# A change to a kernel

A Trainium2 kernel in raw Bass. Each change is traced through the code before it is run; then its result is given, and at the end why.

## The inputs

From the reference program:

~~~python
D_MODEL = 1024
BATCH = 1
SEQ = 512
DEPTH = 1
DEC_BATCH = 8
DEC_SEQ = 8
PAST_LEN = 4096
PAGE_SIZE = 128
M_HEADS = 4
M_DK = D_MODEL // 8
M_DV = D_MODEL // M_HEADS
G_HEADS = 4
G_DK = D_MODEL // 8
G_DV = D_MODEL // G_HEADS
G_RANK = 16
G_TAU = 16.0
D_FF = 2688
CONV_W = 3
PLE_DIM = 256
CHUNK = 64
EPS = 1e-6
MQK_W = M_HEADS * M_DK
MV_W = M_HEADS * M_DV
GK_W = G_HEADS * G_DK
GV_W = G_HEADS * G_DV
IN_SIZES = [MQK_W, MQK_W, MV_W, M_HEADS, M_HEADS, MV_W,
            GK_W, GK_W, GV_W, G_RANK, GV_W,
            D_MODEL, D_MODEL]
N_IN = sum(IN_SIZES)
SPLIT_IDX = [int(v) for v in np.cumsum(IN_SIZES)[:-1]]
kernel_name = "mlstm_gla_gated_hybrid_step"
_drawn_inputs = setup_inputs
def setup_inputs(seed: int = 0) -> dict:
    key = jax.random.key(seed)
    ks = iter(jax.random.split(key, 40))
    def nrm(shape, scale):
        return jax.random.normal(next(ks), shape, jnp.float32) * scale
    def gain(shape):
        return 1.0 + nrm(shape, 0.05)
    d = {}
    d['x_prompt'] = nrm((BATCH, SEQ, D_MODEL), 1.0)
    d['x_sample'] = nrm((DEC_BATCH, DEC_SEQ, D_MODEL), 1.0)
    d['state_mlstm_C'] = nrm((DEPTH, DEC_BATCH, M_HEADS, M_DK, M_DV), 0.05)
    d['state_mlstm_n'] = nrm((DEPTH, DEC_BATCH, M_HEADS, M_DK), 0.5)
    d['state_mlstm_m'] = nrm((DEPTH, DEC_BATCH, M_HEADS), 1.0)
    d['state_gla_S'] = nrm((DEPTH, DEC_BATCH, G_HEADS, G_DK, G_DV), 0.1)
    d['state_ffn_conv'] = nrm((DEPTH, DEC_BATCH, CONV_W - 1, D_FF), 1.0)
    d['p_prompt'] = nrm((DEPTH, BATCH, SEQ, PLE_DIM), 1.0)
    d['p_sample'] = nrm((DEPTH, DEC_BATCH, DEC_SEQ, PLE_DIM), 1.0)
    d['norm_mix_g'] = gain((DEPTH, D_MODEL))
    d['w_in'] = nrm((DEPTH, D_MODEL, N_IN), D_MODEL ** -0.5)
    d['b_mi'] = nrm((DEPTH, M_HEADS), 0.1)
    d['b_mf'] = jnp.linspace(3.0, 6.0, M_HEADS, dtype=jnp.float32)[None, :] + nrm((DEPTH, M_HEADS), 0.1)
    d['g_mnorm'] = gain((DEPTH, MV_W))
    d['w_lr2'] = nrm((DEPTH, G_RANK, GK_W), G_RANK ** -0.5)
    d['b_lr2'] = nrm((DEPTH, GK_W), 0.1)
    d['g_gnorm'] = gain((DEPTH, GV_W))
    d['w_pa'] = nrm((DEPTH, MV_W, D_MODEL), MV_W ** -0.5)
    d['w_pb'] = nrm((DEPTH, GV_W, D_MODEL), GV_W ** -0.5)
    d['w_o'] = nrm((DEPTH, D_MODEL, D_MODEL), 0.5 * D_MODEL ** -0.5)
    d['norm_ffn_g'] = gain((DEPTH, D_MODEL))
    d['w_up'] = nrm((DEPTH, D_MODEL, 2 * D_FF), D_MODEL ** -0.5)
    d['conv_w'] = nrm((DEPTH, CONV_W, D_FF), CONV_W ** -0.5)
    d['conv_b'] = nrm((DEPTH, D_FF), 0.02)
    d['w_down'] = nrm((DEPTH, D_FF, D_MODEL), 0.5 * D_FF ** -0.5)
    d['norm_ple_g'] = gain((DEPTH, D_MODEL))
    d['w_ple_gate'] = nrm((DEPTH, D_MODEL, D_MODEL), D_MODEL ** -0.5)
    d['w_ple_proj'] = nrm((DEPTH, PLE_DIM, D_MODEL), 0.5 * PLE_DIM ** -0.5)
    d['final_norm_g'] = gain((D_MODEL,))
    return d
def setup_inputs(seed=0):
    import zlib
    import numpy as np
    out = dict(_drawn_inputs(seed))
    spreads = {}
    factors = {'g_mnorm': 7.476, 'g_gnorm': 6.989, 'conv_b': 8.0, 'norm_ple_g': 133.857}
    for name, (base, spread) in spreads.items():
        noise = np.random.default_rng([zlib.crc32(name.encode()), seed]).standard_normal(out[name].shape)
        drawn = base * np.exp(spread * noise) if base else spread * noise
        out[name] = __import__('jax').numpy.asarray(drawn.astype(out[name].dtype))
    for name, factor in factors.items():
        out[name] = (out[name] * factor).astype(out[name].dtype)
    return out
~~~

## The kernel

This version passes the check below. Parts that the changes do not touch are left out, as marked.

~~~python
from contextlib import ExitStack
import numpy as np
import concourse.bass as bass
from concourse import mybir
F32 = mybir.dt.float32
F32R = mybir.dt.float32r
I8 = mybir.dt.int8
ALU = mybir.AluOpType
ACT = mybir.ActivationFunctionType
P = 128
D = 1024
KT = D // P
TP, NB, LS = 512, 8, 8
TS = NB * LS
T = TP + TS
HALF = T // 2
QT = 32
EARLY = 6
H = 4
DK, DV = 128, 256
L = 128
NC = TP // L
FF = 2688
FT = FF // P
PLE = 256
PK = PLE // P
RANK = 16
TAU = 16.0
EPS = 1e-6
NY_POOL = 3
NGT = 4
WARM_PRODUCTS = 15
IDLE_PRODUCTS = 7
V_BY_VECTOR = {"mv": (1, 3), "gv": (0, 1, 3)}
UW = 2048
NORM_MIX, NORM_M, NORM_G, NORM_FFN, NORM_PLE, NORM_OUT = range(6)
PROMPT_LEVELS = [16, 8, 4, 2, 1, 64, 32]
SAMPLE_LEVELS = [4, 2, 1]
ZMO, ZGG, ZGA, ZGB = 0, 8, 16, 24
def chunk_span(c):
    return (c * L, L) if c < NC else (TP, TS)
def plan():
    units = [("mq", i) for i in range(2)] + [("mk", i) for i in range(2)] + [("mv", i) for i in range(4)]
    units += [("gq", i) for i in range(2)] + [("gk", i) for i in range(2)] + [("gv", i) for i in range(4)]
    units += [(n, i) for n in ("mo", "gg", "ga", "gb") for i in range(4)]
    units += [(n, i) for n in ("pa", "pb", "wo") for i in range(4)]
    units += [("up", i) for i in range(FT)] + [("down", i) for i in range(2 * KT)]
    units += [("pproj", 0)] + [("pgate", i) for i in range(6)]
    at = {x: n for n, x in enumerate(units)}
    sched = [("norm_in",)]
    def lo(u):
        if u >= 1 and u + 1 < len(units) and units[u + 1] != ("pgate", 4):
            sched.append(("lo", u + 1))
    def unit(kind, i, after=None, before=()):
        u = at[(kind, i)]
        sched.append(("unit", u))
        late = {"mv": 1, "gv": 1, "up": -1, "down": -1, "pproj": 4, "pgate": -1}.get(kind, 0)
        halves = kind == "pgate" and u + 1 < len(units) and units[u + 1] != ("pgate", 4)
        if late < 0 and kind != "pgate":
            lo(u)
        sched.extend(before)
        for n in range(2 if kind == "pgate" else len(tiles_of(kind, i))):
            sched.append(("tile", u, n))
            if halves and n == 0:
                sched.append(("lo_half", u + 1, 0))
            ahead = n == late and (kind, i) in (("gb", 3), ("pa", 3))
            if ahead:
                lo(u)
            sched.extend((after or {}).get(n, ()))
            if n == late and not ahead:
                lo(u)
    def units_of(kind, n, after):
        for i in range(n):
            unit(kind, i, {0: after.get(2 * i, ()), 1: after.get(2 * i + 1, ())})
    unit("mq", 0)
    sched += [("misc",), ("rsum", 0), ("lo", 1), ("rspread", 0), ("misc_scale",)]
    unit("mq", 1, {0: [("both",)], 1: [("rows", 0)]})
    units_of("mk", 2, {0: [("rows", 1)], 1: [("rows", 2)], 3: [("rows", 3)]})
    unit("mv", 0, {h: [("la", h)] for h in range(H)})
    unit("mv", 1, {0: [("la_exp",)], 1: [("m1", NC)], 2: [("la_ln",)], 4: [("la_min",)]})
    unit("mv", 2, {0: [("hpre", "m", 0)], 2: [("hout", "m", 0)], 3: [("hk", "m", 0, 0)]})
    unit("mv", 3, {0: [("hk", "m", 0, 1)], 2: [("m1", 0)], 4: [("hk", "m", 0, 2)]})
    units_of("gq", 2, {0: [("hk", "m", 0, 3), ("m2", 0), ("m1", 1)],
                       1: [("m2", 1), ("tnorm", "m", 0), ("m1", 2), ("sload", 1)],
                       2: [("m2", 2), ("m1", 3)], 3: [("m2", 3), ("tnorm", "m", 1), ("la_scan", 0)]})
    units_of("gk", 2, {0: [("hpre", "m", 1), ("la_scan", 1)], 1: [("hout", "m", 1), ("la_scan", 2), ("tnorm", "m", 2)],
                       2: [("hk", "m", 1, 0), ("la_scan", 3)], 3: [("hk", "m", 1, 1)]})
    def lpre(c, g):
        return [("lsub", c, g), ("lmul", c, g)]
    def gpre(c):
        return [("gpre", c), ("lsub", c, 0), ("gmul", c), ("lmul", c, 0)]
    chain = {}
    for c in range(NC):
        chain[4 * c] = [("gkt", c), ("lev", c, 0), *lpre(c, 1)]
        chain[4 * c + 1] = [("lev", c, 1), *lpre(c, 2), *([("tnorm", "g", c - 1)] if c else [])]
        chain[4 * c + 2] = [("lev", c, 2), *lpre(c, 3)]
        chain[4 * c + 3] = [("lev", c, 3), ("gout", c), *gpre(c + 1)]
    chain[4 * NC] = [("gkt", NC), ("lev", NC, 0), *lpre(NC, 1), ("sload", 2)]
    chain[4 * NC + 1] = [("lev", NC, 1), ("gload",)]
    unit("gv", 0, {0: [("hk", "m", 1, 2)], 2: [("hk", "m", 1, 3)]})
    unit("gv", 1, {0: [("tn_a", "m", 3)], 2: [("tn_b", "m", 3)]})
    unit("gv", 2, {0: gpre(0)[:2], 2: gpre(0)[2:]})
    unit("gv", 3, {0: chain[0], 3: chain[1]})
    units_of("mo", 4, {n: chain[n + 2] for n in range(KT)})
    units_of("gg", 4, {n: chain[n + 2 + KT] for n in range(KT)})
    units_of("ga", 4, {0: [("hpre", "g", 0)], 1: [("hout", "g", 0), ("tnorm", "m", NC)],
                       2: [("hk", "g", 0, 0)], 3: [("hk", "g", 0, 1), ("tnorm", "g", NC - 1)],
                       4: [("hk", "g", 0, 2)], 5: [("hk", "g", 0, 3), ("bt", "m", 0)],
                       6: [("sload", 3), ("bt", "m", 1), ("bt", "m", 2)], 7: [("hpre", "g", 1), ("bt", "m", 3)]})
    units_of("gb", 4, {0: [("hout", "g", 1)], 1: [("hk", "g", 1, 0)], 2: [("hk", "g", 1, 1), ("tnorm", "g", NC)],
                       3: [("hk", "g", 1, 2)], 4: [("hk", "g", 1, 3)], 5: [("bt", "m", 4), ("bt", "m", 5)],
                       6: [("bt", "m", 6), ("bt", "m", 7)]})
    units_of("pa", 4, {0: [("bt", "g", 0)], 1: [("bt", "g", 1), ("bt", "g", 2)],
                       **{n: [("bt", "g", n + 1)] for n in range(2, KT - 1)}})
    units_of("pb", 4, {})
    units_of("wo", 4, {})
    for i in range(FT):
        unit("up", i, before=(("rsum", 1), ("rspread", 1)) if i == 0 else ())
    for i in range(2 * KT):
        unit("down", i)
    unit("pproj", 0, {KT - 2: [("rsum", 2)]}, )
    out = {11: [("rsum", 3)], 12: [("rroot", 3)], 13: [("rspread", 3), ("yout", 0)], 14: [("yout", 1), ("yout", 2)],
           15: [("yout", n) for n in range(3, 5)]}
    for i in range(4):
        unit("pgate", i, {n: out.get(2 * i + n, ()) for n in range(2)}, before=(("rspread", 2),) if i == 0 else ())
    for i in (2, 3):
        for n in (2, 3):
            g = 2 * i + n + 2
            sched.append(("tile", at[("pgate", i)], n))
            sched.extend(out.get(g, ()))
        if i == 2:
            sched.append(("split", at[("pgate", 4)]))
    for i in (4, 5):
        unit("pgate", i, {n: out.get(2 * i + 4 + n, ()) for n in range(2)})
    sched += [("rsum", 4), ("rspread", 4)]
    return units, sched
MID = {("mq", 1, 0): {4: ("rspread", 0)},
       ("up", 0, 0): {KT - 1: ("rsum", 1)}, ("up", 0, 1): {4: ("rspread", 1)},
       ("pgate", 0, 0): {KT: ("rspread", 2)}}
SPANS = [(2 * L, T), (0, 2 * L)]
X_PIECES = [(0, 1), (1, 2), (2, 4), (4, 6), (6, 8)]
SECOND_HALF = {1: 1, 3: 2, 5: 3, 13: 5}
PLE_ORDER = [(0, n) for n in range(KT)] + [(1, (n + 4) % KT) for n in range(KT)]
def chunks_of(n):
    return {3: (2, 3, 4), 4: (0, 1)}.get(n, tuple(range(NC + 1)))
def levels_of(c, g):
    return (PROMPT_LEVELS if c < NC else SAMPLE_LEVELS)[2 * g:2 * g + 2]
def tiles_of(kind, i):
    if kind in ("mv", "gv"):
        return [(kind, (i, c)) for c in range(NC + 1)]
    if kind == "up":
# ... lines 152 to 154 left out
    if kind == "pproj":
        return [("pproj", n) for n in range(KT)]
    if kind == "pgate":
        return [("pgate", g) for g in {0: (0, 1), 1: (2, 3), 2: (4, 5, 8, 9), 3: (6, 7, 10, 11),
                                       4: (12, 13), 5: (14, 15)}[i]]
    return [(kind, 2 * i), (kind, 2 * i + 1)]
def aux_jobs(stage):
    if stage[0] in ("rsum", "gkt"):
        return 1 + (stage[0] == "gkt")
    if stage[0] in ("rspread", "bt", "la", "misc"):
        return 1 if stage == ("rspread", 3) else 2
    if stage[0] == "rows":
        return 3 if stage[1] == 3 else 0
    if stage[0] == "m1":
        return 4
    if stage[0] in ("m2", "gout"):
        return 2 * H
    if stage[0] == "lev":
        return len(levels_of(*stage[1:]))
    if stage[0] in ("hout", "hk"):
        return 1 if stage[0] == "hout" else 4
    return 0
def build(nc, ins, outs):
    units, sched = plan()
    tile_at, job_at, nt, nj = {}, {}, 0, 0
    bank_of, use_of, bank0 = [], [], 0
    tiles_until = {}
    for s in sched:
        if s[0] == "unit":
            tile_at[s] = nt
        elif s[0] == "tile":
            tile_at[s] = nt
            nt += 1
            tiles_until[s[1]] = nt
        job_at[s] = nj
        n = aux_jobs(s)
        for k in range(n):
            bank_of.append(3 - k if s == ("rspread", 0) else k if s[0] == "m1" else (bank0 + k) % 4)
            use_of.append(bank_of.count(bank_of[-1]))
        bank0 += n
        nj += n
    zs = nc.dram_tensor("gate_scratch", [32, P, T], F32).ap()
    hs = nc.dram_tensor("residual_scratch", [KT, P, T], F32).ap()
    with ExitStack() as ctx:
        base = 16512
        where = [base]
        def at(name, shape, dt, offset):
            return nc.alloc_sbuf_tensor_at(name, shape, dt, offset=offset)
        def put(name, shape, dt=F32):
            n = int(np.prod(shape[1:])) * (1 if dt == I8 else 4)
            t = at(name, shape, dt, where[0])
            where[0] += (n + 31) // 32 * 32
            return t
# ... lines 208 to 210 left out
        NMASK = where[0]
# ... lines 212 to 225 left out
        CONVST = where[0]
# ... lines 227 to 231 left out
        X = where[0]
# ... lines 233 to 235 left out
        VM = X + 36864
        vm = at("vm", [P, NC + 1, H, DV + 1], F32, VM)
        xT = at("xT", fm, F32, VM)
        VG = VM + 20576
# ... lines 240 to 247 left out
        QM = VG + 20480
# ... lines 249 to 260 left out
        QG = QM + 18432
        la_x = at("la_x", [P, H, T], F32, QG)
        la_z = at("la_z", [P, H, T], F32, QG + 9216)
        gq = at("gq", [P, H, T], F32, QG)
# ... lines 265 to 268 left out
        ST = QG + 18432
        st = [at(f"st{i}", [P, NB, DV + 1], F32, ST + 8224 * i) for i in range(2)]
# ... lines 271 to 280 left out
        QB = G0 + 8192
# ... lines 282 to 287 left out
        MK = QB + 6400 + 1056
# ... lines 289 to 293 left out
        SM = MK + 6912
# ... lines 295 to 318 left out
        FS = X + 36864 + 2 * FT * T * 4
        GW = 2 + TP + NB * (2 + LS)
# ... lines 321 to 340 left out
        ps = ctx.enter_context(nc.psum_tensor("ps", [P, 2, 2, 512], F32))
        aux = ctx.enter_context(nc.psum_tensor("aux", [P, 4, 512], F32))
        def sem(name):
            return ctx.enter_context(nc.semaphore(name))
        def sems(name, n):
            return [sem(f"{name}{i}") for i in range(n)]
        raw_in = sems("raw_in", 2)
# ... lines 348 to 358 left out
        tile_ready = sem("tile_ready")
        tile_free = sems("tile_free", 2)
        aux_ready = sem("aux_ready")
        aux_free = sems("aux_free", 4)
        const_in = sem("const_in")
        convst_in = sem("convst_in")
        both_ready = sem("both_ready")
        ident_in = sem("ident_in")
        gains_in = sem("gains_in")
        x_in = sems("x_in", len(X_PIECES))
        dve_step = sem("dve_step")
        act_step = sem("act_step")
# ... lines 371 to 391 left out
        p_pre = sem("p_pre")
        p_exp = sem("p_exp")
        qt_ready = sem("qt_ready")
        kt_ready = sem("kt_ready")
        at_ready = sem("at_ready")
        attd_ready = sem("attd_ready")
        gat_ready = sem("gat_ready")
        c_ready = sem("c_ready")
        s_ready = sem("s_ready")
        kv_go = sem("kv_go")
        kv_hi = sem("kv_hi")
        blk_ready = sem("blk_ready")
        st_in = sems("st_in", 2)
        st_n = sem("st_n")
        st_new = sem("st_new")
        st_out = [sems(f"st_out{e}_", 2) for e in range(2)]
        cp_out = sem("cp_out")
        out_done = sem("out_done")
        h_out = sem("h_out")
        la_abs = sem("la_abs")
        la_ln = sem("la_ln")
        cum_ready = sem("cum_ready")
        g_go = sem("g_go")
        eb_ready = sem("eb_ready")
        kd_sub = sem("kd_sub")
        kd_exp = sem("kd_exp")
        kf_ready = sem("kf_ready")
        xl_sub = sem("xl_sub")
        xl_exp = sem("xl_exp")
        xl_ready = sem("xl_ready")
        stg_full = sem("stg_full")
        stg_out = sems("stg_out", 2)
        tn_pre = sem("tn_pre")
        tn_root = sem("tn_root")
        tn_done = sem("tn_done")
        gt_in = sems("gt_in", NGT)
        gt_sig = sem("gt_sig")
        gt_used = sem("gt_used")
# ... lines 430 to 435 left out
        mg_lo = sem("mg_lo")
        xr_in = sems("xr_in", 2)
        h_pre = sem("h_pre")
        c_hi = sem("c_hi")
        c_lo = sem("c_lo")
        hs_out = sems("hs_out", 2)
        ff_g = sem("ff_g")
        ff_cv = sem("ff_cv")
# ... lines 444 to 465 left out
        def two(ap):
            return ap.rearrange("p (a b) -> p a b", a=2)
        def tile(t):
            return ps[:, t % 2, :, 0:HALF]
        def bcast(ap, n, where_):
            shape = list(ap.shape)
            return ap.unsqueeze(where_).broadcast_to(shape[:where_] + [n] + shape[where_:])
        def f32(ap):
            return ap.bitcast(F32)
        def pair_no(which, p):
            return 2 * (which == "g") + p
        ST_LOADED = [16, 80, 96, 160]
        def hm_of(x, k):
            return x[k // 4][:, k % 4, :]
        def both_of(k):
            x, k0 = both[0 if k < 4 else 1 if k < 6 else 2]
            return x[:, k - k0, :]
        def half_of(e):
            return slice(TS * e, TS * (e + 1))
        def quarter_of(e):
            return slice(QT * e, QT * (e + 1))
# ... lines 487 to 497 left out
        def m1_no(c):
            return (c + 1) % (NC + 1)
        def pair_of(which):
            return (qt_s, ktok_s, att_s, kh_s, v2_s) if which == "m" else (qt, ktok, att, kh, v2)
        def xl_buffer(c, g, n):
            return (xl01[:, 0], xl01[:, 1], xl2[:, 0], xl3[:, 0])[2 * (g % 2) + n]
        @block.sync
        def _(sp):
            sp.dma_start(gains[:, :, :], ins["gains"]).then_inc(gains_in, 16)
            for u, (kind, i) in enumerate(units):
# ... lines 508 to 525 left out
                else:
                    src = {"pa": "w_pa", "pb": "w_pb", "wo": "w_o", "up": "w_up", "pproj": "w_pproj",
                           "pgate": "w_pgate", "down": "w_down"}.get(kind, "w_in")
                    if src == "w_in":
# ... lines 530 to 532 left out
                        if u == 1:
                            sp.dma_start(ident[:, :], ins["ident"]).then_inc(ident_in, 16)
                            for n, dst in (("cmask", cmaskf[:, :, :]), ("nmask", nmask[:, :, :]),
                                           ("sel", sel[:, :, :]), ("bmask", bmask[:, :]), ("convw", convw[:, :, :]),
                                           ("convb", convb[:, :]), ("blr", blr[:, :]), ("bgate", bgate[:, :]),
                                           ("m0", m0[:, :]), ("wlr", wlr[:, :]), ("nst", nst[:, :, :])):
                                sp.dma_start(dst, ins[n]).then_inc(const_in, 16)
                    elif kind == "down":
                        a, b = (0, 11 * P) if i % 2 == 0 else (11 * P, FF)
                        sp.dma_start(wraw[:, s, 0:b - a], ins["w_down"][i // 2, :, a:b]).then_inc(raw_in[s], 16)
                    else:
                        sp.dma_start(wraw[:, s, :], ins[src][i % 4 if kind == "pgate" else i, :, :]).then_inc(raw_in[s], 16)
            for g, (a, n) in enumerate(PLE_ORDER[:KT + NY_POOL]):
                sp.wait_ge(yp_ready if a else y_ready, g - a * KT + 1)
                lo, hi = SPANS[a]
                sp.dma_start(outs["yT"][:, n, lo:hi], yt[:, n, lo:hi]).then_inc(y_out, 16)
        NCONST = 11 * 16
        def raw_count(u):
            return 16 * (u // 2 + 1)
        def width(u):
            kind, i = units[u]
            if kind == "down":
                return 11 * P if i % 2 == 0 else 10 * P
            return UW
        def used(eng, u):
            kind, i = units[u]
            if kind == "down" and i % 2 == 0:
                eng.wait_ge(half_done, i // 2 + 1)
            else:
                eng.wait_ge(tile_ready, tiles_until[u])
        @block.gpsimd
        def _(pool):
            pool.wait_ge(rs_ready, 5)
            lo, hi = SPANS[1]
            for k, (_, n) in enumerate(PLE_ORDER[KT:KT + NY_POOL]):
                pool.wait_ge(y_pre, k + 1)
                nc.gpsimd.tensor_tensor(yt[:, n, lo:hi], yt[:, n, lo:hi], rsv[:, lo:hi], ALU.mult)\
                    .then_inc(yp_ready, 1)
        @block.tensor
        def _(pe):
            def bank(j):
                if use_of[j] > 1:
                    pe.wait_ge(aux_free[bank_of[j]], use_of[j] - 1)
                return aux[:, bank_of[j], :]
            def slot(t):
                if t >= 2:
                    pe.wait_ge(tile_free[t % 2], t // 2)
            def rsum(n):
                if n == 4:
                    for _ in range(IDLE_PRODUCTS):
# ... lines 583 to 593 left out
                mm.then_inc(aux_ready, 1)
            def rspread(n):
                pe.wait_ge(rs_diag, n + 1)
                j, d = job_at[("rspread", n)], vrs if n else sq[:, 1]
# ... lines 598 to 611 left out
            def rows_of(x):
                return lambda k: x[:, k, :]
            def mid_stage(s):
                (rsum if s[0] == "rsum" else rspread)(s[1])
            def product(t, blocks, hi, lo, s, start=True, stop=True, ready=None, mid={}, low_part=None):
                for n, (col, k) in enumerate(blocks):
                    if n in mid:
                        mid_stage(mid[n])
                    if ready:
                        for q, before in ready:
                            pe.wait_ge(q, before + k + 1)
                    first, last = start and n == 0, stop and n == len(blocks) - 1
                    wh, wl = whi[:, s, col:col + P], wlo[:, s, col:col + P]
# ... lines 625 to 642 left out
            def span_product(t, place, s, low_part, ready=None, mid={}):
                (lo, hi), m = SPANS[place[0]], place[1] % 2
                out = ps[:, t % 2, 0, 0:hi - lo]
                if low_part is None:
                    for k in range(KT):
                        for q, before in ready or ():
                            pe.wait_ge(q, before + k + 1)
                        col = (2 * k + m) * P
                        wh, wl = whi[:, s, col:col + P], wlo[:, s, col:col + P]
# ... lines 652 to 962 left out
        def _(dve):
            V = nc.vector
            n_step = [0]
            def link(ins):
                n_step[0] += 1
                ins.then_inc(dve_step, 1)
                dve.wait_ge(dve_step, n_step[0])
            def job(j):
                dve.wait_ge(aux_ready, j + 1)
                return aux[:, bank_of[j], :]
            def free(ins, j):
                ins.then_inc(aux_free[bank_of[j]], 1)
# ... lines 975 to 985 left out
            def lo_part(u):
                s, n = u % 2, width(u)
                dve.wait_ge(split_hi, u + 1)
                V.tensor_tensor(wlo[:, s, 0:n], wraw[:, s, 0:n], f32(whi[:, s, 0:n]), ALU.subtract)\
                    .then_inc(split_lo, 1)
            def lo_half(u, half):
                s, n = u % 2, width(u) // 2
                cols = slice(half * n, (half + 1) * n)
                dve.wait_ge(split_hi, u + 1)
                i = V.tensor_tensor(wlo[:, s, cols], wraw[:, s, cols], f32(whi[:, s, cols]), ALU.subtract)
                if half == 1:
                    i.then_inc(split_lo, 1)
            def rsum(n, j):
                ms, y, t = stat[:, 0, :], rscol[:, :] if n == 0 else stat[:, 1, :], stat[:, 2, :]
                b = job(j)
# ... lines 1001 to 1008 left out
                if n != 3:
                    rroot(n)
            def rroot(n):
                ms, y, t = stat[:, 0, :], rscol[:, :] if n == 0 else stat[:, 1, :], stat[:, 2, :]
                c0, c1 = chunks_of(n)[0], min(chunks_of(n)[-1] + 1, NC)
# ... lines 1014 to 1025 left out
                i.then_inc(rs_diag, 1)
            def rspread(n, j):
                out = rsv if n else rs
                if n >= 3:
# ... lines 1030 to 1039 left out
                dve.sem_inc(rs_ready, 1)
            def split_lo_of(dst, src, hi, done):
                V.tensor_tensor(dst, src, f32(hi), ALU.subtract).then_inc(done, 1)
            def add_square(n, x):
                if n == 0:
                    link(V.tensor_tensor(acc[:, :], x, x, ALU.mult))
                else:
                    link(V.tensor_tensor(sq2[:, :], x, x, ALU.mult))
                    i = V.tensor_tensor(acc[:, :], acc[:, :], sq2[:, :], ALU.add)
                    if n == KT - 1:
                        i.then_inc(sq_sum, 1)
                    else:
                        link(i)
# ... lines 1053 to 1168 left out
            def merge_ple(g):
                n, (lo, hi) = PLE_ORDER[g][1], SPANS[g // KT]
                x = sgp[:, g % 2, 0:hi - lo]
                if g == 0:
                    dve.wait_ge(pj_ready, KT // 2)
                dve.wait_ge(pg_sig, g + 1)
                link(V.tensor_tensor(x, x, pj[:, n, lo:hi], ALU.mult))
                V.tensor_tensor(h3[:, n, lo:hi], x, h2[:, n, lo:hi], ALU.add).then_inc(h3_new, 1)
            def sum_square(g):
# ... lines 1178 to 1186 left out
                else:
                    i.then_inc(sq_used, 1)
                    dve.wait_ge(sq_used, g - g // KT + 1)
            def yout(n):
                lo, hi = SPANS[0]
                V.scalar_tensor_tensor(yt[:, n, lo:hi], h3[:, n, lo:hi], gains[:, NORM_OUT, n:n + 1],
                                       rsv[:, lo:hi], ALU.mult, ALU.mult).then_inc(y_ready, 1)
            def gt_take():
                k = ng["gt"]
                ng["gt"] += 1
                dve.wait_ge(gt_sig, k + 1)
                return k
            def tnorm(which, c):
# ... lines 1200 to 1203 left out
                S = [nsm[:, k, 0:hn] for k in range(6)]
# ... lines 1205 to 1222 left out
            def tnorm_apply(which, c):
# ... lines 1224 to 1226 left out
                S = [nsm[:, k, 0:hn] for k in range(6)]
# ... lines 1228 to 1242 left out
            for s in sched:
# ... lines 1244 to 1274 left out
                elif s[0] == "tile":
# ... lines 1276 to 1280 left out
                        V.scalar_tensor_tensor((vm if kind == "mv" else vg)[half_of(h % 2), NC, h // 2, 0:DV],
                                               ps[0:TS, t % 2, 0, 0:DV], rscol[0:TS, NC:NC + 1], vlow[kind][:, :],
                                               ALU.mult, ALU.add).then_inc(tile_free[t % 2], 1)
# ... lines 1284 to 1288 left out
                    elif i[1] in V_BY_VECTOR[kind]:
                        h, c = i
                        if kind == "gv" and h == 0:
                            dve.wait_ge(cp_out, 16)
                            dve.wait_ge(aux_ready, job_at[("m1", NC - 1)] + 4)
                        dve.wait_ge(tile_ready, t + 1)
                        dst = vm[:, c, h, 0:DV] if kind == "mv" else vg[:, c, h, :]
# ... lines 1296 to 1338 left out
                elif s[0] == "rows" and s[1] == 0:
                    dve.wait_ge(const_in, NCONST)
                    dve.wait_ge(misc_rows, 48)
                    R = [x[:, :] for x in rowt]
# ... lines 1343 to 1359 left out
                elif s[0] == "rows" and s[1] == 2:
# ... lines 1361 to 1372 left out
                    link(V.tensor_tensor(rowc[:, 4, :], rowc[:, 2, :], rowc[:, 1, :], ALU.add))
                    def spread(dst, row, k):
                        for lo, hi, n, w, c0 in ((0, TP, NC, L, 0), (TP, T, NB, LS, NC)):
                            V.tensor_tensor(dst[:, lo:hi].rearrange("p (c s) -> p c s", s=w),
                                            row[:, lo:hi].rearrange("p (c s) -> p c s", s=w),
                                            bcast(rowc[:, k, c0:c0 + n], w, 2), ALU.add)
# ... lines 1379 to 1544 left out
                        def late(x):
                            return x.rearrange("p h (b s) -> p h b s", s=2 * w)[:, :, :, w:]
                        if c < NC:
                            i = V.copy_predicated(late(attd[:, :, :]), late(bcast(cmaskq[:, k, :], H, 1)),
                                                  b[:, 0:H * QT // 2].rearrange("p (h b s) -> p h b s", h=H, s=w))
                        else:
                            for e in range(2):
                                r = half_of(e)
                                i = V.copy_predicated(late(att[r, 0:2, 0:TS]), late(bcast(cmask[r, k, :], 2, 1)),
                                                      b[r, 0:TS].rearrange("p (h b s) -> p h b s", h=2, s=w))
                        free(i, j + n)
                        dve.wait_ge(aux_free[bank_of[j + n]], use_of[j + n])
                    if c < NC and g == 2:
                        dve.sem_inc(attd_ready, 1)
                    elif c == NC and g == 1:
                        dve.sem_inc(at_ready, 1)
                elif s[0] == "gout":
                    c = s[1]
                    if c == 0:
                        for k in range(2):
                            dve.wait_ge(st_out[1][k], 16 * 4)
                    for h in range(H):
                        b = job(j + h)
                        new = gst[:, (c + 1) % 2, h, :]
                        if c == 0:
                            i = V.tensor_copy(new, b[:, 0:DV])
                        else:
                            i = V.scalar_tensor_tensor(new, gst[:, c % 2, h, :], pw[:, h, L - 1:L], b[:, 0:DV],
                                                       ALU.mult, ALU.add)
                        free(i, j + h)
                        dve.wait_ge(aux_free[bank_of[j + h]], use_of[j + h])
                        dve.sem_inc(s_ready, 1)
                elif s[0] == "hpre":
                    which, p = s[1], s[2]
                    q = pair_no(which, p)
                    dve.wait_ge(aux_ready, j)
# ... lines 1581 to 1597 left out
                    for e in range(2):
                        dve.wait_ge(st_in[e], ST_LOADED[q])
                        if which == "m":
                            V.tensor_copy(st[e][:, :, DV], nst[:, 2 * p + e, :]).then_inc(st_n, 1)
                    if which == "m":
                        dve.wait_ge(st_n, 2 * (p + 1))
                elif s[0] == "hout":
                    continue
                elif s[0] == "hk":
                    which, p, i = s[1:]
                    wd = DV + 1 if which == "m" else DV
                    for e in range(2):
                        h = 2 * p + e
                        for g in range(2):
                            n, r = 4 * g + i, 2 * e + g
                            b, x = job(j + r), st[e][:, n, 0:wd]
                            k = carry[:, h, NC + n:NC + n + 1] if which == "m" else \
                                pw[:, h, (n + 1) * LS - 1:(n + 1) * LS]
# ... lines 1616 to 1618 left out
                    if which == "m" and i == 3:
                        for e in range(2):
                            n = V.tensor_copy(nout[:, 2 * p + e, 0:NB], st[e][:, :, DV])
                        link(n)
                    dve.sem_inc(st_new, 1)
                elif s[0] == "tnorm":
                    tnorm(s[1], s[2])
                    tnorm_apply(s[1], s[2])
                elif s[0] == "tn_a":
                    tnorm(s[1], s[2])
                elif s[0] == "tn_b":
                    tnorm_apply(s[1], s[2])
                elif s[0] == "bt":
                    which, n = s[1], s[2]
                    b = job(j)
                    if which == "m" and n == KT // 2:
                        for k in range(2):
                            dve.wait_ge(st_out[k][0], 16 * 8)
                            dve.wait_ge(st_out[k][1], 16 * 8)
                    g = gt_take()
                    if which == "g":
                        V.tensor_tensor(gt[:, g % NGT, :], gt[:, g % NGT, :], sgt[:, :], ALU.mult).then_inc(silu_used, 1)
                        dve.wait_ge(silu_used, n + 1)
                    k = gains[:, NORM_M if which == "m" else NORM_G, n:n + 1]
                    free(V.scalar_tensor_tensor(bt_t[:, 0, 0:TP], b, k, gt[:, g % NGT, 0:TP], ALU.mult, ALU.mult), j)
                    free(V.scalar_tensor_tensor(bt_t[:, 0, TP:], job(j + 1)[:, 0:TS], k, gt[:, g % NGT, TP:],
                                                ALU.mult, ALU.mult), j + 1)
                    for a in range(2):
                        dve.wait_ge(aux_free[bank_of[j + a]], use_of[j + a])
                    dve.sem_inc(gt_used, 1)
                    dve.sem_inc(bt_pre, 1)
                    m = n + (KT if which == "g" else 0)
                    dve.wait_ge(bt_hi, m + 1)
                    split_lo_of(hm_of(hmlo, n) if which == "m" else alo[:, n, :], bt_t[:, 0, :],
# ... lines 1653 to 1655 left out
        def _(act):
            A = nc.scalar
            n_step = [0]
            def link(ins):
                n_step[0] += 1
                ins.then_inc(act_step, 1)
                act.wait_ge(act_step, n_step[0])
            def hi_part(u):
                s, n = u % 2, width(u)
                act.wait_ge(raw_in[s], raw_count(u))
                if u >= 2:
                    used(act, u - 2)
                A.activation(whi[:, s, 0:n], wraw[:, s, 0:n], ACT.Copy).then_inc(split_hi, 1)
            def root(src, dst, done):
                A.activation(dst, src, ACT.Sqrt).then_inc(done, 1)
            gate_use = []
            for s in sched:
                if s[0] == "bt":
                    gate_use.append(((ZMO if s[1] == "m" else ZGG) + s[2], s[1] == "g"))
                elif s[0] == "tile" and units[s[1]][0] in ("pa", "pb"):
                    kind, i = tiles_of(*units[s[1]])[s[2]]
                    gate_use.append(((ZGA if kind == "pa" else ZGB) + i, False))
            ng = {"gt": 0, "gl": 0, "stg": 0, "tn": 0, "lv": 0}
            def gate_load():
                k = ng["gl"]
                if k >= len(gate_use):
                    return
                ng["gl"] += 1
                if k >= NGT:
                    act.wait_ge(gt_used, k - NGT + 1)
                z = gate_use[k][0]
                act.wait_ge(stg_out[z % 2], 16 * (z // 2 + 1))
                act.dma_start(gt[:, k % NGT, :], zs[z, :, :]).then_inc(gt_in[k % NGT], 16)
            def gate_sigmoid():
                k = ng["gt"]
                ng["gt"] += 1
                act.wait_ge(gt_in[k % NGT], 16 * (k // NGT + 1))
                silu = gate_use[k][1]
                if silu:
                    m = sum(x[1] for x in gate_use[:k])
                    if m:
                        act.wait_ge(silu_used, m)
                A.activation(sgt[:, :] if silu else gt[:, k % NGT, :], gt[:, k % NGT, :], ACT.Sigmoid).then_inc(gt_sig, 1)
            def square(g):
                n, (lo, hi) = PLE_ORDER[g][1], SPANS[g // KT]
                act.wait_ge(h3_new, g + 1)
                if g >= 2:
                    m = g - 2
                    if m % KT == KT - 1:
                        act.wait_ge(sq_sum, 4)
                    else:
                        act.wait_ge(sq_used, m - m // KT + 1)
                A.activation(sqp[g % 2][:, lo:hi], h3[:, n, lo:hi], ACT.Square).then_inc(h3_sq, 1)
                if 0 <= g - KT < NY_POOL:
                    A.activation(yt[:, n, lo:hi], h3[:, n, lo:hi], ACT.Copy,
                                 scale=gains[:, NORM_OUT, n:n + 1]).then_inc(y_pre, 1)
            def state_load(q):
                if q == 2:
                    for k in range(2):
                        act.wait_ge(st_out[0][k], 16 * 4)
                    act.wait_ge(cp_out, 32)
                src = ins["C_in"] if q < 2 else ins["S_in"]
                for e in range(2):
                    act.dma_start(st[e][:, :, 0:DV], src[2 * (q % 2) + e, :, :, :]).then_inc(st_in[e], 16)
            def state_reload(q, i):
                src = ins["C_in"] if q < 2 else ins["S_in"]
                for e in range(2):
                    act.wait_ge(st_out[e][i % 2], 16 * (2 * (q - 1) + i // 2 + 1))
                    act.dma_start(st[e][:, i:NB:4, 0:DV], src[2 * (q % 2) + e, :, i:NB:4, :]).then_inc(st_in[e], 16)
            def copy_out(j, dst, src_p, wd):
                act.wait_ge(aux_ready, j + 1)
                i = A.activation(dst, aux[0:src_p, bank_of[j], 0:wd], ACT.Copy)
                i.then_inc(aux_free[bank_of[j]], 1)
                act.wait_ge(aux_free[bank_of[j]], use_of[j])
                act.sem_inc(h_out, 1)
            for n, (k0, k1) in enumerate(X_PIECES):
                act.dma_start(xT[:, k0:k1, :], ins["xT"][:, k0:k1, :]).then_inc(x_in[n], 16)
            act.wait_ge(init_done, 1)
            A.activation(stat[:, 0, :], stat[:, 1, :], ACT.Sqrt).then_inc(act_warm, 1)
            act.wait_ge(act_warm, 1)
            act.wait_ge(gains_in, 16)
            for s in sched:
                j, t = job_at[s], tile_at.get(s)
                if s[0] == "norm_in":
                    for n, (k0, k1) in enumerate(X_PIECES):
# ... lines 1741 to 1750 left out
                    for k in range(KT):
# ... lines 1752 to 1754 left out
                        if k == 3:
                            hi_part(1)
                elif s[0] == "unit":
                    u = s[1]
                    if u >= 1 and u + 1 < len(units) and units[u + 1] != ("pgate", 4):
                        hi_part(u + 1)
                elif s[0] == "split":
                    hi_part(s[1])
                elif s[0] == "tile":
                    kind, i = tiles_of(*units[s[1]])[s[2]]
                    tt = t
                    if kind in ("mv", "gv"):
                        h, c = i
                        if c in V_BY_VECTOR[kind]:
# ... lines 1769 to 1776 left out
                        if kind == "gv" and h == 0 and c == 2:
                            act.wait_ge(cp_out, 16)
                            act.wait_ge(aux_ready, job_at[("m1", NC - 1)] + 4)
                        if kind == "mv" and h == 0 and c == 2:
                            state_load(0)
# ... lines 1782 to 1872 left out
                elif s[0] == "both":
                    act.wait_ge(misc_out, 1)
                    for dst, r0, n in ((rowt[ROW_LI], 0, H), (rowt[ROW_XF], H, H), (glr, 2 * H, RANK)):
                        act.dma_start(dst[:, :], misc_t[r0:r0 + n, :]).then_inc(misc_rows, 16)
                elif s == ("rows", 0):
                    act.wait_ge(row_abs, 1)
# ... lines 1879 to 1881 left out
                elif s == ("rows", 2):
# ... lines 1883 to 1888 left out
                    act.dma_start(outs["m"], mout[:, :]).then_inc(out_done, 16)
                elif s[0] == "m1":
                    c = s[1]
                    t0, ln = chunk_span(c)
                    act.wait_ge(p_pre, m1_no(c) + 1)
                    A.activation(pw[0:ln, :, 0:ln], pw[0:ln, :, 0:ln], ACT.Exp).then_inc(p_exp, 1)
                elif s[0] == "m2":
                    c = s[1]
                    for h in range(H):
                        copy_out(j + H + h, vm[:, c, h, :], P, DV + 1)
                    if c == NC - 1:
                        act.wait_ge(c_ready, NC * H + 1)
                        act.dma_start(outs["C_p"], cst[:, 0, :, 0:DV]).then_inc(cp_out, 16)
                elif s[0] == "hpre":
                    which, p = s[1], s[2]
                    wd = DV + 1 if which == "m" else DV
                    act.wait_ge(kv_go, pair_no(which, p) + 1)
                    _, ks, _, kx, vx = pair_of(which)
                    A.activation(kx[:, :], ks[:, p, :], ACT.Copy)
                    A.activation(vx[:, 0, 0:wd], (vm if which == "m" else vg)[:, NC, p, 0:wd], ACT.Copy)\
                        .then_inc(kv_hi, 1)
                elif s[0] == "hout":
                    which, p = s[1], s[2]
                    copy_out(j, (vm if which == "m" else vg)[:, NC, 2 + p, :], P, DV + 1 if which == "m" else DV)
                elif s[0] == "hk":
                    which, p, i = s[1:]
                    q = pair_no(which, p)
                    act.wait_ge(st_new, 4 * q + i + 1)
                    dst = outs["C_s"] if which == "m" else outs["S_s"]
                    for e in range(2):
                        act.dma_start(dst[2 * p + e, :, i:NB:4, :], st[e][:, i:NB:4, 0:DV]).then_inc(st_out[e][i % 2], 16)
                    if p == 0 and i:
                        state_reload(q + 1, i - 1)
                    if which == "m" and p == 1 and i == 3:
                        act.dma_start(outs["n"], nout[:, :, :]).then_inc(out_done, 16)
                elif s[0] == "sload":
                    if s[1] == 2:
                        state_load(2)
                    else:
                        state_reload(s[1], 3)
                elif s[0] == "la_exp":
                    act.wait_ge(la_abs, H)
                    link(A.activation(la_x[:, :, :], la_x[:, :, :], ACT.Exp, scale=-1.0))
                elif s[0] == "la_ln":
                    A.activation(la_x[:, :, :], la_x[:, :, :], ACT.Ln, bias=1.0).then_inc(la_ln, 1)
                elif s[0] == "gpre":
                    c = s[1]
                    t0, ln = chunk_span(c)
                    act.wait_ge(g_go, c + 1)
                    act.wait_ge(kd_sub, c + 1)
                    A.activation(kf[:, :, 0:ln], kf[:, :, 0:ln], ACT.Exp, scale=1 / TAU).then_inc(kd_exp, 1)
# ... lines 1940 to 1969 left out
                elif s[0] == "gout":
# ... lines 1971 to 1973 left out
                    if c == NC - 1:
                        act.wait_ge(s_ready, NC * H)
                        act.dma_start(outs["S_p"], gst[:, 0, :, :]).then_inc(cp_out, 16)
                elif s[0] in ("tnorm", "tn_b"):
                    ng["tn"] += 1
                    act.wait_ge(tn_pre, ng["tn"])
                    hn = H if s[2] < NC else 2
                    root(nsm[:, 2, 0:hn], nsm[:, 3, 0:hn], tn_root)
                elif s[0] == "gload":
                    act.wait_ge(at_ready, NC + 2)
                    for _ in range(NGT):
                        gate_load()
                elif s[0] == "bt":
                    m = s[2] + (KT if s[1] == "g" else 0)
                    gate_sigmoid()
                    act.wait_ge(bt_pre, m + 1)
                    A.activation(hm_of(hmhi, s[2]) if s[1] == "m" else ahi[:, s[2], :], bt_t[:, 0, :], ACT.Copy)\
                        .then_inc(bt_hi, 1)
                    gate_load()
            act.wait_ge(out_done, 48)
            act.wait_ge(y_out, 16 * 2 * KT)
            for k in range(2):
                act.wait_ge(st_out[k][0], 16 * 8)
                act.wait_ge(st_out[k][1], 16 * 8)
            act.wait_ge(cp_out, 32)
def pack(w, width):
    k, n = w.shape
    v = w.reshape(k // P, P, n // width, width).transpose(2, 1, 0, 3)
    return np.ascontiguousarray(v).reshape(n // width, P, k // P * width)
def vec(g):
    return np.ascontiguousarray(g.reshape(-1, P).T)
def constants():
    i = np.arange(P)
    s, t = i[:, None], i[None, :]
    cmask = np.zeros((P, 8, P), np.float32)
    for n, w in enumerate(PROMPT_LEVELS):
        cmask[:, n, :] = (s // (2 * w) == t // (2 * w)) & (s // w % 2 == 0) & (t // w % 2 == 1)
    cmask[:, 7, :] = s == t
    nmask = np.full((P, 2, P), -1e30, np.float32)
# ... lines 2013 to 2019 left out
def kernel(x_prompt, x_sample, state_mlstm_C, state_mlstm_n, state_mlstm_m, state_gla_S,
# ... lines 2021 to 2026 left out
    def tokens(p, s):
        x = np.concatenate([a(p).reshape(TP, -1), a(s).reshape(TS, -1)], axis=0)
        return np.ascontiguousarray(x.T.reshape(-1, P, T).transpose(1, 0, 2))
# ... lines 2030 to 2032 left out
    col = {n: w[:, o[k]:o[k + 1]] for k, n in enumerate(
        ("mq", "mk", "mv", "mi", "mf", "mo", "gq", "gk", "gv", "glr", "gg", "ga", "gb"))}
    main = np.concatenate([col[n] for n in ("mq", "mk", "mv", "gq", "gk", "gv", "mo", "gg", "ga", "gb")], axis=1)
    misc = np.concatenate([col["mi"], col["mf"], col["glr"]], axis=1)
    misc_cols = np.zeros((P, KT, 32), np.float32)
# ... lines 2038 to 2059 left out
    ins = {n: nc.dram_tensor(f"in_{n}", x.shape, mybir.dt.from_np(x.dtype), kind="ExternalInput").ap()
# ... lines 2061 to 2063 left out
    outs = {n: nc.dram_tensor(f"out_{n}", s, F32, kind="ExternalOutput").ap() for n, s in shapes.items()}
# ... lines 2065 to 2078 left out
~~~

## The check

Each version is built for the chip and then run in the instruction-level simulator with its race detector on. The run must end, and the outputs must be finite and agree with the reference within bounds. A version can fail by a data race, a semaphore race, a deadlock, NaN or inf, wrong values, a read of memory that it has not written, or a refusal by the build. The simulator fills memory that was never written with NaN and refuses most reads of bytes that still belong to an earlier tile.

## Change 1, to the kernel above

~~~diff
--- before.py
+++ after.py
@@ -78,10 +78,10 @@
     units_of("mk", 2, {0: [("rows", 1)], 1: [("rows", 2)], 3: [("rows", 3)]})
     unit("mv", 0, {h: [("la", h)] for h in range(H)})
     unit("mv", 1, {0: [("la_exp",)], 1: [("m1", NC)], 2: [("la_ln",)], 4: [("la_min",)]})
-    unit("mv", 2, {0: [("hpre", "m", 0)], 2: [("hout", "m", 0)], 3: [("hk", "m", 0, 0)]})
-    unit("mv", 3, {0: [("hk", "m", 0, 1)], 2: [("m1", 0)], 4: [("hk", "m", 0, 2)]})
-    units_of("gq", 2, {0: [("hk", "m", 0, 3), ("m2", 0), ("m1", 1)],
-                       1: [("m2", 1), ("tnorm", "m", 0), ("m1", 2), ("sload", 1)],
+    unit("mv", 2, {0: [("hpre", "m", 0)], 2: [("hout", "m", 0)], 3: [("hk", "m", 0, 0)], 4: [("hk", "m", 0, 1)]})
+    unit("mv", 3, {0: [("hk", "m", 0, 2)], 1: [("hk", "m", 0, 3)], 3: [("m1", 0)]})
+    units_of("gq", 2, {0: [("m2", 0), ("m1", 1), ("reload", 0), ("reload", 1)],
+                       1: [("m2", 1), ("tnorm", "m", 0), ("m1", 2), ("reload", 2), ("reload", 3)],
                        2: [("m2", 2), ("m1", 3)], 3: [("m2", 3), ("tnorm", "m", 1), ("la_scan", 0)]})
     units_of("gk", 2, {0: [("hpre", "m", 1), ("la_scan", 1)], 1: [("hout", "m", 1), ("la_scan", 2), ("tnorm", "m", 2)],
                        2: [("hk", "m", 1, 0), ("la_scan", 3)], 3: [("hk", "m", 1, 1)]})
@@ -110,8 +110,7 @@
     units_of("gb", 4, {0: [("hout", "g", 1)], 1: [("hk", "g", 1, 0)], 2: [("hk", "g", 1, 1), ("tnorm", "g", NC)],
                        3: [("hk", "g", 1, 2)], 4: [("hk", "g", 1, 3)], 5: [("bt", "m", 4), ("bt", "m", 5)],
                        6: [("bt", "m", 6), ("bt", "m", 7)]})
-    units_of("pa", 4, {0: [("bt", "g", 0)], 1: [("bt", "g", 1), ("bt", "g", 2)],
-                       **{n: [("bt", "g", n + 1)] for n in range(2, KT - 1)}})
+    units_of("pa", 4, {n: [("bt", "g", n)] for n in range(KT)})
     units_of("pb", 4, {})
     units_of("wo", 4, {})
     for i in range(FT):
@@ -119,7 +118,7 @@
     for i in range(2 * KT):
         unit("down", i)
     unit("pproj", 0, {KT - 2: [("rsum", 2)]}, )
-    out = {11: [("rsum", 3)], 12: [("rroot", 3)], 13: [("rspread", 3), ("yout", 0)], 14: [("yout", 1), ("yout", 2)],
+    out = {11: [("rsum", 3)], 13: [("rspread", 3), ("yout", 0)], 14: [("yout", 1), ("yout", 2)],
            15: [("yout", n) for n in range(3, 5)]}
     for i in range(4):
         unit("pgate", i, {n: out.get(2 * i + n, ()) for n in range(2)}, before=(("rspread", 2),) if i == 0 else ())
@@ -131,7 +130,7 @@
         if i == 2:
             sched.append(("split", at[("pgate", 4)]))
     for i in (4, 5):
-        unit("pgate", i, {n: out.get(2 * i + 4 + n, ()) for n in range(2)})
+        unit("pgate", i, {n: out.get(2 * i + 4 + n, ()) for n in range(2)}, before=(("rroot", 3),) if i == 4 else ())
     sched += [("rsum", 4), ("rspread", 4)]
     return units, sched
 MID = {("mq", 1, 0): {4: ("rspread", 0)},
@@ -188,6 +187,7 @@
             tiles_until[s[1]] = nt
         job_at[s] = nj
         n = aux_jobs(s)
+        bank0 -= bank0 % 4 if s[0] == "m2" else 0
         for k in range(n):
             bank_of.append(3 - k if s == ("rspread", 0) else k if s[0] == "m1" else (bank0 + k) % 4)
             use_of.append(bank_of.count(bank_of[-1]))
@@ -1917,10 +1917,12 @@
                     dst = outs["C_s"] if which == "m" else outs["S_s"]
                     for e in range(2):
                         act.dma_start(dst[2 * p + e, :, i:NB:4, :], st[e][:, i:NB:4, 0:DV]).then_inc(st_out[e][i % 2], 16)
-                    if p == 0 and i:
+                    if q == 2 and i:
                         state_reload(q + 1, i - 1)
                     if which == "m" and p == 1 and i == 3:
                         act.dma_start(outs["n"], nout[:, :, :]).then_inc(out_done, 16)
+                elif s[0] == "reload":
+                    state_reload(1, s[1])
                 elif s[0] == "sload":
                     if s[1] == 2:
                         state_load(2)
~~~

### Trace

1. The diff, hunk by hunk.
- `plan`, units `mv` 2 and 3 and tiles 0 and 1 of `gq`: `("hk","m",0,1..3)` come one to four tiles earlier and `("m1",0)` comes one later. `("sload",1)` is dropped and `("reload",0..3)` are added. This touches `st[e]`, `st_out[e][0..1]`, `st_in[e]` and the `aux` banks.
- `pa`: `("bt","g",n)` now follows tile n. This touches the `gt` ring, `sgt`, `bt_t`, `bt_pre` and `bt_hi`.
- `out`, and unit `pgate` 4: `("rroot",3)` moves from after tile 12 to before it.
- `build`: `bank0` is rounded down to a multiple of four at `m2`. This touches `bank_of` and `use_of`.
- ACT `hk`: the reload condition goes from `p == 0 and i` to `q == 2 and i`. A new `reload` stage calls `state_reload(1, s[1])`.

2. Stage coverage. Do all four quarter loads of pair 1 still happen? `("reload",0)` to `("reload",3)` call `state_reload(1,0..3)`, each adding 16 per e to `st_in[e]`. `state_load(0)` gives 16, so the total is 16 + 64 = 80, which matches `ST_LOADED[1] = 80` waited on in `("hpre","m",1)`. That stage is at `gk` tile 0, after both reload pairs. For pair 3, `q == 2` with i = 1, 2, 3 loads quarters 0, 1, 2, and `("sload",3)` loads quarter 3. The count is 96 + 64 = 160, which agrees. `aux_jobs(("reload", k))` falls through to `return 0`, so no job numbers are lost.

3. Which `st_out` increments are in flight when the reloads wait? In the ACT `hk` branch each stage waits `st_new >= 4*q + i + 1` and issues, per e, a store of `st[e][:, i:NB:4, 0:DV]` with `.then_inc(st_out[e][i % 2], 16)`. For q = 0:
- i = 0 adds 16 to `st_out[e][0]`.
- i = 1 adds 16 to `st_out[e][1]`.
- i = 2 adds 16 to `st_out[e][0]`.
- i = 3 adds 16 to `st_out[e][1]`.

4. The old order on ACT. At hk 1, `state_reload(1,0)` waited `st_out[e][0] >= 16*(0+0+1) = 16` before the i = 2 store was issued, so only store 0 could meet it. At hk 2, `state_reload(1,1)` waited `st_out[e][1] >= 16` before the i = 3 store was issued. At hk 3, `state_reload(1,2)` waited for 32 on semaphore 0, which is the total of all it had been given. `sload 1` did the same for semaphore 1. Each wait was either on a single store or on the full sum.

5. The new order on ACT. With q = 0 the condition `q == 2 and i` is false, so stores 0, 1, 2 and 3 are issued with no `st_out` wait between them. Only after `gq` tile 0 does `state_reload(1,0)` wait `st_out[e][0] >= 16`. By then stores 0 and 2 have both been started on that semaphore, for a possible 32. `state_reload(1,1)` waits `st_out[e][1] >= 16` with stores 1 and 3 both started.

6. Does something else order store 0 before store 2? The ACT waits between them are `st_new`, those of `hi_part` at unit `mv` 3 (`raw_in`, `tile_ready`), and whatever the V tiles of units `mv` 2 and 3 require. `st_new` is raised by DVE when it has updated `st[e]`, not when a store lands. DVE does not wait on `st_out` in its printed `hk` lines (a few are left out). The DVE waits on `st_out` that are printed stand in `gout` (16 * 4) and `bt` (16 * 8), both later. Issue order on the ACT queue does not help. The Trainium skill's DMA page says each of up to 16 engines posts its own +1, that completion is not FIFO per issuing engine, and that two DMAs in flight sharing one semaphore let a wait pass before the earlier one has fully landed.

7. What follows from that. `st_out[e][0] >= 16` can be met by, say, 12 increments of store 0 and 4 of store 2. The load into `st[e][:, 0:NB:4, 0:DV]` can then be issued before store 0 has fully landed. The wait is ambiguous in which increments meet it. The same holds for e = 1 and for quarter 1.

8. Do quarters 2 and 3 have it? `state_reload(1,2)` waits `16*(0+1+1) = 32` on semaphore 0, the full sum of stores 0 and 2. `state_reload(1,3)` waits 32 on semaphore 1. Both are exact.

9. Is pair q = 1 similarly loose? Its stores i = 0..3 also run without intermediate waits, in both versions, but the next wait is `state_load(2)` at `16 * 4 = 64` on `st_out[0][k]`, with `gout` doing the same for `st_out[1][k]`. 64 is the sum of all four stores on each semaphore, so no subset meets it. For q = 2, `state_reload(3,0)` waits 16*(4+0+1) = 80 at hk 1, before store 2 is issued. That is unique.

10. Bank rounding at `m2`. Can two jobs share a bank unguarded? `use_of` is computed from `bank_of` as it grows, and PE's `bank(j)` waits `aux_free[bank] >= use_of[j] - 1`. The eight `m2` jobs get banks 0..3 twice. `copy_out(j+H+h)` on ACT and the consumer of job j+h share bank h, and PE writes the second only after the first is freed. Rewinding `bank0` just renumbers cyclically, and the counts follow. PE's own `m2` body is left out.

11. `bt` under `pa`. `gate_use` is built by walking `sched`, so the loads, `gate_sigmoid` and `gt_take` all follow the new interleaving. The order `bt g n` after tile n still covers n = 0..7 before `pb`. `sgt` is guarded by `silu_used >= m`. The `m` stages all precede `pa`, so `bt_pre` and `bt_hi` keep order m = 0..15.

12. `rroot` 3. It still follows `("rsum",3)` (entry 11, last tile of `pgate` 3) and precedes `("rspread",3)` at entry 13. Its body is left out, so nothing further is claimed.

13. Weighing. The semaphore-sharing fault in steps 5 to 7 needs only the printed ACT lines, and no wait separates the two stores on one semaphore before the threshold 16 is tested. It arises at the first reload, in `gq` tile 0, ahead of the `pa` and `pgate` changes. The primary defect is a wait that different increments can meet. The forecast is that the race detector rejects `st_out[e][0] >= 16` as a semaphore race.

Verdict before the run: it fails with a semaphore race (chance of passing: 6 in 100).

### Result

The version failed with a semaphore race.

~~~text
SemaphoreRace: Activation (I-13603) waits for semaphore $170 st_out0_0 >= 16, which can be met by Activation (I-13551) (incremented it to 16) and also by Activation (I-13567) (incremented it to 32): on hardware the wait may pass after either.
~~~

## Trying a fix

Step 5 found this fault: I-13603 is the `>= 16` wait of `state_reload(1, 0)`, and I-13551 and I-13567, which reach 16 and 32, are stores 0 and 2. The wait must count both; `state_reload(1, 1)` has the same slip. Pair 3 stays.

~~~diff
--- before.py
+++ after.py
@@ -1721,5 +1721,5 @@
                 src = ins["C_in"] if q < 2 else ins["S_in"]
                 for e in range(2):
-                    act.wait_ge(st_out[e][i % 2], 16 * (2 * (q - 1) + i // 2 + 1))
+                    act.wait_ge(st_out[e][i % 2], 16 * (2 * (q - 1) + (2 if q == 1 else i // 2 + 1)))
                     act.dma_start(st[e][:, i:NB:4, 0:DV], src[2 * (q % 2) + e, :, i:NB:4, :]).then_inc(st_in[e], 16)
             def copy_out(j, dst, src_p, wd):
~~~

All four reloads of pair 1 now wait for 32, the full sum of the two stores on their semaphore, and both are issued earlier on Activation, so neither a partial count nor a deadlock arises there. Pair 3 keeps 80 and 96, and `st_in` still totals 80. The remaining risk is a second fault in the `m2` bank rounding, `bt` or `rroot` moves, whose bodies are partly left out; it weighs less than the cure. Chance of passing: 85 in 100.

The patched version passed the check.

The pass bears out that, with all four stores of pair 0 issued first, it is enough that a reload of pair 1 counts both stores on its semaphore; the patched version was not run on a chip. It cures the fault and keeps every hunk. It gives up an overlap: the loads of quarters 0 and 1 can no longer start before stores 2 and 3 land. The bank rounding and the `bt` and `rroot` moves passed together with it, so none is proven alone.

## Why change 1 failed

The rule comes from the message and from the DMA page of the Trainium skill: up to 16 engines post their own +1, so two DMAs in flight on one semaphore can fill a count before the first has landed. The base kernel was protected because `if p == 0 and i` placed reload i - 1 before store i + 1, the next store on that semaphore. On a chip the wait may likewise pass early. Within one ring the reload's write comes after store 0's read, but nothing orders the two across engines, so where their packets for the same bytes run on different engines the reload may overwrite quarter 0 of `st[e]` while store 0 still reads it.

The trace in hindsight. The forecast was right, by the right cause; steps 5 to 7 decided it. Recounted for the failing version: the thresholds for q = 1 are 16, 16, 32, 32, so only quarters 0 and 1 are ambiguous; `state_load(2)` waits 64, four stores; `state_reload(3, 0)` waits 80, five stores. Steps 10 and 12 touched left-out bodies (the PE part of `m2`, `rroot`) and said so. The patched version keeps the bank rounding, the `bt` order and the `rroot` move, so its pass settles those doubts, for the simulator only.

To carry over. When stages that issue DMAs and the waits on their shared semaphore are moved apart, recount for each wait how many increments may already be in flight; a threshold below that sum is ambiguous unless the increments that it leaves out are ordered after those that it counts.
